# A change to a kernel

A Trainium2 kernel in Tile. Each change is traced through the code before it is run; then its result is given, and at the end why.

## The inputs

From the reference program:

~~~python
D_MODEL = 1024
BATCH = 1
SEQ = 256
DEPTH = 1
NSA_HEADS = 16
NSA_GROUPS = 4
NSA_HPG = NSA_HEADS // NSA_GROUPS
NSA_DK = 64
NSA_DV = 64
CMP_LEN = 32
CMP_STRIDE = 16
CMP_HIDDEN = 256
SEL_BLOCK = 64
SEL_TOPK = 16
WINDOW = 512
MLA_HEADS = 8
MLA_Q_RANK = 256
MLA_KV_RANK = 128
MLA_NOPE = 64
MLA_ROPE = 32
MLA_V = 128
ROPE_THETA = 10000.0
REL_BUCKETS = 32
REL_MAX_DIST = 128
D_FF = 2816
CONV_WIDTH = 3
Q_BLOCK = 128
RMS_EPS = 1e-6
NEG_INF = -1e30
IN_SPLITS = (
    ("nsa_q", NSA_HEADS * NSA_DK),
    ("k_cmp", NSA_GROUPS * NSA_DK),
    ("v_cmp", NSA_GROUPS * NSA_DV),
    ("k_slc", NSA_GROUPS * NSA_DK),
    ("v_slc", NSA_GROUPS * NSA_DV),
    ("k_win", NSA_GROUPS * NSA_DK),
    ("v_win", NSA_GROUPS * NSA_DV),
    ("nsa_gate", NSA_HEADS * 3),
    ("mla_cq", MLA_Q_RANK),
    ("mla_ckv", MLA_KV_RANK),
    ("mla_krope", MLA_ROPE),
    ("merge_a", D_MODEL),
    ("merge_b", D_MODEL),
)
IN_COLS = sum(w for _, w in IN_SPLITS)
~~~

The reference program's inputs, by name, type and shape:

~~~text
x: float32 [1, 256, 1024]
c: float32 [1, 1024]
positions: int32 [1, 256]
rel_bias_table: float32 [32, 16]
ada_w: float32 [1, 1024, 6144]
ada_b: float32 [1, 6144]
norm_mix_g: float32 [1, 1024]
w_in: float32 [1, 1024, 5072]
cmp_pos_k: float32 [1, 32, 64]
cmp_w1_k: float32 [1, 2048, 256]
cmp_w2_k: float32 [1, 256, 64]
cmp_pos_v: float32 [1, 32, 64]
cmp_w1_v: float32 [1, 2048, 256]
cmp_w2_v: float32 [1, 256, 64]
mla_q_norm_g: float32 [1, 256]
mla_w_uq: float32 [1, 256, 768]
mla_kv_norm_g: float32 [1, 128]
mla_w_ukv: float32 [1, 128, 1536]
w_o: float32 [1, 1024, 1024]
norm_ffn_g: float32 [1, 1024]
ffn_w_gate: float32 [1, 1024, 2816]
ffn_w_up: float32 [1, 1024, 2816]
ffn_conv_w: float32 [1, 3, 2816]
ffn_conv_b: float32 [1, 2816]
ffn_w_down: float32 [1, 2816, 1024]
final_norm_g: float32 [1024]
~~~

## The kernel

This version passes the check below.

~~~python
from contextlib import ExitStack
import numpy as np
import concourse.bass as bass
import concourse.tile as tile
from concourse import bacc, mybir
from concourse.bass_utils import run_bass_kernel_spmd
F32 = mybir.dt.float32
F32R = mybir.dt.float32r
I32 = mybir.dt.int32
AF = mybir.ActivationFunctionType
ALU = mybir.AluOpType
AX = mybir.AxisListType
S, D = 256, 1024
KT = D // 128
H, G, DK = 16, 4, 64
NC = 15
MH = 8
FT = 22
SCALE = 0.125
MSCALE = 96.0 ** -0.5
BIG = 1e30
EPS = 1e-6
C_ADAB, C_GMIX, C_GFFN, C_GFIN, C_QN, C_KVN, C_CW, C_CB, C_C, C_PK, C_PV = (
    0, 48, 56, 64, 72, 74, 75, 141, 163, 171, 187)
N_PAR = 203
C_ID, C_MASK, C_VM, C_ROWV, C_IF, C_SGN = 0, 128, 512, 520, 521, 522
N_CST = 523
N_A = 14
ADA_PE = (0,)
def body(tc, a, out, dbg=None):
    nc = tc.nc
    with ExitStack() as ctx:
        cp = ctx.enter_context(tc.tile_pool(name="cp", bufs=1))
        sp = ctx.enter_context(tc.tile_pool(name="sp", bufs=25))
        st = ctx.enter_context(tc.tile_pool(name="st", bufs=3))
        tp = ctx.enter_context(tc.tile_pool(name="tp", bufs=2))
        pa = ctx.enter_context(tc.tile_pool(name="pa", bufs=2, space=bass.MemoryType.PSUM))
        dp = ctx.enter_context(tc.tile_pool(name="dp", bufs=1, space=bass.MemoryType.DRAM))
        uid = [0]
        def nm(s):
            uid[0] += 1
            return f"{s}_{uid[0]}"
        def dump(name, ap):
            if dbg is not None and name in dbg:
                nc.sync.dma_start(dbg[name], ap)
        def s4(dt, shape=(128, 4, 256)):
            return sp.tile(list(shape), dt, tag="s4", name=nm("s4"))
        class Big:
            def __init__(self, dt):
                self.t = [s4(dt), s4(dt)]
            def __getitem__(self, i):
                p, k = i[0], i[1]
                return self.t[k // 4][(p, k % 4) + tuple(i[2:])]
        big = Big
        def l4(dt, shape):
            return tp.tile(list(shape), dt, tag="L", name=nm("L"), bufs=4)
        def t1(tag, dt=F32, shape=(128, 256), bufs=2):
            return tp.tile(list(shape), dt, tag=tag, name=nm(tag), bufs=bufs)
        def t4(shape, dt=F32):
            return tp.tile(list(shape), dt, tag="t4", name=nm("t4"), bufs=2)
        def bank(tag):
            return pa.tile([128, 512], F32, tag=tag, name=nm(tag), bufs={"lg": 2, "pt": 2, "mm": 2}.get(tag, 1))
        def free(ap, dims, off=0):
            return bass.AP(tensor=ap.tensor, offset=ap.offset + off, ap=[ap.ap[0]] + [list(d) for d in dims])
        chunks, pending = [], []
        def plan(src, cols, n=1):
            chunks.append((src, cols))
        def prefetch(n):
            while chunks and len(pending) < n:
                src, cols = chunks.pop(0)
                raw = st.tile([128, cols], F32, tag="raw", name=nm("raw"), bufs=4)
                nc.sync.dma_start(raw[:], src)
                hi = st.tile([128, cols], F32R, tag="hi", name=nm("hi"))
                lo = st.tile([128, cols], F32R, tag="lo", name=nm("lo"))
                nc.scalar.activation(hi[:], raw[:], AF.Copy)
                nc.vector.tensor_tensor(lo[:], raw[:], hi[:], ALU.subtract)
                pending.append((hi, lo))
        def nextw():
            prefetch(3)
            return pending.pop(0)
        for k in range(8):
            for c in range(2):
                plan(a["wA"][k, :, c * (N_A // 2) * 128:(c + 1) * (N_A // 2) * 128], N_A // 2 * 128)
        for t in range(8 - (N_A - 8)):
            plan(a["wq"][t], 1024)
        for k in range(8):
            plan(a["wvg"][k], 560)
        for kv in range(2):
            for c in range(4):
                plan(a["cw1"][kv, c], 1024)
        for i in range(3):
            plan(a["wc"][i], 1024)
        plan(a["wkr"], 512)
        for t in range(8):
            plan(a["wm"][0, t], 1024)
        plan(a["wuk"], 512)
        plan(a["wuq"][0], 1024)
        plan(a["wuq"][1], 1024)
        plan(a["wuv"], 1024)
        for t in range(8):
            plan(a["wm"][1, t], 1024)
        for t in range(8):
            plan(a["wo"][t], 1024)
        for f in range(FT):
            plan(a["wg"][f], 1024)
            plan(a["wu"][f], 1024)
            if f > 0:
                plan(a["wd"][f - 1], 1024)
        plan(a["wd"][FT - 1], 1024)
        def mm(o, l, r, start, stop, **kw):
            nc.tensor.matmul(o, l, r, start=start, stop=stop, **kw)
        def mm3(o, wh, wl, ah, al, start, stop, **kw):
            mm(o, wh, ah, start, False, **kw)
            mm(o, wh, al, False, False, **kw)
            mm(o, wl, ah, False, stop, **kw)
        posi = t1("mi", I32, bufs=3)
        nc.scalar.dma_start(posi[:], bass.AP(tensor=a["pos"].tensor, offset=a["pos"].offset, ap=[[0, 128], [1, 256]]))
        cst = cp.tile([128, N_CST], F32, name="cst")
        nc.scalar.dma_start(cst[:], a["cst"])
        par = cp.tile([128, N_PAR], F32, name="par")
        nc.sync.dma_start(par[:], a["par"])
        xT = big(F32)
        for i in range(2):
            nc.sync.dma_start(xT.t[i][:], a["xT"][:, 4 * i:4 * i + 4, :])
        tabx = cp.tile([33, 16], F32, name="tabx")
        nc.scalar.dma_start(tabx[0:32, :], a["tab"])
        oneh = t4([33, 384])
        nc.scalar.dma_start(oneh[:], a["oneh"])
        ident = cst[:, C_ID:C_ID + 128]
        ones = cp.tile([128, 128], F32, name="ones")
        nc.vector.memset(ones[:], 1.0)
        mhalf = cp.tile([128, 2], F32, name="mhalf")
        nc.vector.memset(mhalf[:], -0.5)
        w2k = cp.tile([128, 2, 2, 64], F32, name="w2k")
        w2v = cp.tile([128, 2, 64], F32, name="w2v")
        def rstd_of(tiles, width):
            ps = bank("ms")
            sqs = []
            for i, t in enumerate(tiles):
                sq = t1("sq")
                nc.scalar.activation(sq[:], t, AF.Square)
                for tt in range(2):
                    mm(ps[:, tt:tt + 1], sq[:, tt * 128:tt * 128 + 128], ones[:, 0:1],
                       i == 0 and tt == 0, i == len(tiles) - 1, skip_group_check=True)
            v = tp.tile([128, 4], F32, tag="rv", name=nm("rv"))
            nc.vector.tensor_scalar(v[:, 0:2], ps[:, 0:2], 1.0 / width, EPS, ALU.mult, ALU.add)
            nc.gpsimd.tensor_tensor(v[:, 2:4], v[:, 0:2], mhalf[:], ALU.pow)
            dg = t1("sq")
            for tt in range(2):
                nc.vector.tensor_scalar(dg[:, tt * 128:tt * 128 + 128], ident, v[:, 2 + tt:3 + tt], None, ALU.mult)
            pb = bank("ms")
            mm(pb[:, 0:256], ones[:], dg[:], True, True)
            return pb[:, 0:256]
        posf = t1("mi", bufs=3)
        nc.vector.tensor_copy(posf[:], posi[:])
        trig = cp.tile([128, 2, 256], F32, name="trig")
        ang = t1("mi", bufs=3)
        nc.vector.tensor_scalar(ang[:], posf[:], cst[:, C_IF:C_IF + 1], None, ALU.mult)
        MAGIC = 12582912.0
        PIC = 3.1415925
        t2pi = 2 * np.pi
        cws = []
        for bits in (6, 14, 22):
            c = np.floor(t2pi * 2.0 ** bits) / 2.0 ** bits
            cws.append(c)
            t2pi -= c
        cws.append(t2pi)
        for i, off in ((0, 0.25), (1, 0.0)):
            kk, rr = t1("mi", bufs=3), t1("mi", bufs=3)
            nc.vector.tensor_scalar(kk[:], ang[:], float(np.float32(1 / (2 * np.pi))), off, ALU.mult, ALU.add)
            nc.vector.tensor_scalar(kk[:], kk[:], MAGIC, None, ALU.add)
            nc.vector.tensor_scalar(kk[:], kk[:], -MAGIC, None, ALU.add)
            for n, c in enumerate(cws):
                nc.vector.scalar_tensor_tensor(rr[:], kk[:], -float(np.float32(c)), (ang if n == 0 else rr)[:],
                                               ALU.mult, ALU.add)
            if i == 0:
                nc.vector.tensor_scalar(rr[:], rr[:], float(np.float32(np.pi / 2)), None, ALU.add)
            nc.vector.tensor_scalar(rr[:], rr[:], PIC, -PIC, ALU.min, ALU.max)
            if i == 0:
                nc.scalar.activation(trig[:, 0, :], rr[:], AF.Sin)
            else:
                nc.scalar.activation(trig[:, 1, :], rr[:], AF.Sin, scale=cst[:, C_SGN:C_SGN + 1])
        nc.vector.memset(tabx[32:33, :], -BIG)
        psv = bank("ms")
        mm(psv[0:16, 0:384], tabx[:], oneh[:], True, True)
        vec = t4([16, 384])
        nc.vector.tensor_scalar(vec[:], psv[0:16, 0:384], -1.0, None, ALU.mult)
        vdr = dp.tile([16, 384], F32, name="vdr")
        nc.sync.dma_start(vdr[:], vec[:])
        cond = cp.tile([128, 8], F32, name="cond")
        cth = cp.tile([128, 8], F32, name="cth")
        nc.scalar.activation(cth[:], par[:, C_C:C_C + 8], AF.Tanh, scale=0.5)
        nc.vector.scalar_tensor_tensor(cond[:], cth[:], 1.0, par[:, C_C:C_C + 8], ALU.add, ALU.mult)
        nc.vector.tensor_scalar(cond[:], cond[:], 0.5, None, ALU.mult)
        rsp = rstd_of([xT[:, k, :] for k in range(8)], D)
        rst = t1("rst", bufs=1)
        nc.scalar.activation(rst[:], rsp, AF.Copy)
        rs = rst[:]
        mod = cp.tile([128, 48], F32, name="mod")
        hh, hl = big(F32R), big(F32R)
        accA = [bank(t) for t in ("lg", "lg", "pt", "pt", "o", "mm", "mm")]
        def accp(mt):
            return accA[mt // 2][:, (mt % 2) * 256:(mt % 2) * 256 + 256]
        def modulate(k):
            ads = []
            for c in range(2):
                if k % 3 < 2:
                    ad = l4(F32, [128, 4, 256])
                else:
                    ad = st.tile([128, 4, 256], F32, tag="ad", name=nm("ad"), bufs=2)
                nc.sync.dma_start(ad[:], a["adaA"][k, :, 4 * c:4 * c + 4, :])
                ads.append(ad)
            ps = bank("ms")
            if k in ADA_PE:
                for j in range(2):
                    for i in range(8):
                        mm(ps[:, j:j + 1], ads[i // 4][:, i % 4, j * 128:(j + 1) * 128], cond[:, i:i + 1],
                           i == 0, i == 7)
            else:
                acc = [t1("mg"), t1("mg")]
                for j in range(2):
                    nc.vector.tensor_scalar(acc[j][:], ads[j][:, 0, :], cond[:, 4 * j:4 * j + 1], None, ALU.mult)
                for i in range(1, 4):
                    for j in range(2):
                        nc.vector.scalar_tensor_tensor(acc[j][:], ads[j][:, i, :], cond[:, 4 * j + i:4 * j + i + 1],
                                                       acc[j][:], ALU.mult, ALU.add)
                for j in range(2):
                    for i in range(2):
                        mm(ps[:, j:j + 1], acc[i][:, j * 128:(j + 1) * 128], ones[:, 0:1], i == 0, i == 1)
            nc.vector.tensor_tensor(free(mod[:, k:k + 1], [[8, 2]]), ps[:, 0:2],
                                    free(par[:, C_ADAB + k:C_ADAB + k + 1], [[8, 2]]), ALU.add)
            am = tp.tile([128, 1], F32, tag="am", name=nm("am"))
            nc.vector.scalar_tensor_tensor(am[:], mod[:, 8 + k:9 + k], 1.0, par[:, C_GMIX + k:C_GMIX + k + 1],
                                           ALU.add, ALU.mult)
            hf = t1("hf")
            nc.vector.scalar_tensor_tensor(hf[:], xT[:, k, :], am[:], rs, ALU.mult, ALU.mult)
            nc.scalar.activation(hh[:, k, :], hf[:], AF.Identity, bias=mod[:, k:k + 1])
            nc.vector.scalar_tensor_tensor(hl[:, k, :], hf[:], mod[:, k:k + 1], hh[:, k, :], ALU.add, ALU.subtract)
        modulate(0)
        for k in range(8):
            prefetch(3)
            if k < 7:
                modulate(k + 1)
            for c in range(2):
                w = N_A // 2
                wh, wl = nextw()
                for m in range(w):
                    mt = c * w + m
                    sl = slice(m * 128, m * 128 + 128)
                    mm3(accp(mt), wh[:, sl], wl[:, sl], hh[:, k, :], hl[:, k, :], k == 0 and mt % 2 == 0, k == 7,
                        skip_group_check=True)
        BT = [[s4(F32) for _ in range(2)] for _ in range(2)]
        vd = vdr[:]
        for i in range(4):
            nc.sync.dma_start(BT[i // 2][i % 2][:], bass.AP(tensor=vd.tensor, offset=vd.offset + i * 4 * 384,
                                                              ap=[[1, 128], [384, 4], [1, 256]]))
        def bias_view(h, qt):
            b = BT[h // 8][h % 8 // 4][:, h % 4, :]
            return free(b, [[-1, 256]], 255) if qt else free(b, [[-1, 128]], 127)
        def bias_view_c(g, qt, n):
            return free(BT[g // 2][g % 2][:, 0, :], [[256, 4], [-16, n]], 224 if qt else 96)
        KST = [s4(F32R, (128, 2, 2, 256)) for _ in range(4)]
        QST = [s4(F32R) for _ in range(4)]
        QF = big(F32)
        def q_evac(t, ps):
            nc.scalar.activation(QF[:, t, :], ps, AF.Copy, scale=-SCALE)
            for j in range(2):
                h = 2 * t + j
                q = QST[h // 4][:, h % 4, :]
                src = QF[j * 64:j * 64 + 64, t, :]
                hi = q[j * 64:j * 64 + 64, :]
                lo = q[64 - j * 64:128 - j * 64, :]
                nc.scalar.activation(hi, src, AF.Copy)
                nc.vector.tensor_tensor(lo, src, hi, ALU.subtract)
        for t in range(2, 6):
            q_evac(t, accp(8 + t))
        Bst = []
        for kv in range(2):
            bf = t4([128, 16, 4, 15])
            pcol = C_PK if kv == 0 else C_PV
            for g in range(4):
                ps = accp(kv * 2 + g // 2)
                for p_ in range(2):
                    view = free(ps[(g % 2) * 64:(g % 2) * 64 + 64, :], [[2, 16], [16, 15]], p_)
                    pview = free(par[p_ * 64:p_ * 64 + 64, pcol:pcol + 16], [[1, 16], [0, 15]])
                    nc.vector.tensor_tensor(bf[p_ * 64:p_ * 64 + 64, :, g, :], view, pview, ALU.add)
            bfv = bf[:].rearrange("p m g c -> p m (g c)")
            bs = []
            for i in range(2):
                b = s4(F32R, (128, 8, 128))
                nc.gpsimd.memset(b[:].bitcast(F32), 0.0)
                nc.scalar.activation(b[:, :, 0:60], bfv[:, 8 * i:8 * i + 8], AF.Copy)
                nc.vector.tensor_tensor(b[:, :, 64:124], bfv[:, 8 * i:8 * i + 8], b[:, :, 0:60], ALU.subtract)
                bs.append(b)
            Bst.append(bs)
        for g in range(4):
            for br in range(2):
                ps = accp(4 + br * 2 + g // 2)[(g % 2) * 64:(g % 2) * 64 + 64, :]
                kt = KST[g]
                nc.scalar.activation(kt[0:64, 0, br, :], ps, AF.Copy)
                nc.vector.tensor_tensor(kt[0:64, 1, br, :], ps, kt[0:64, 0, br, :], ALU.subtract)
                nc.vector.tensor_copy(kt[64:128, :, br, :], kt[0:64, :, br, :])
        for t in range(2):
            q_evac(t, accp(8 + t))
        def proj(width=128):
            ps = bank("mm")
            wh, wl = nextw()
            for k in range(8):
                sl = slice(k * width, (k + 1) * width)
                mm3(ps[0:width, 0:256], wh[:, sl], wl[:, sl], hh[:, k, :], hl[:, k, :], k == 0, k == 7)
            return ps[0:width, 0:256]
        for t in range(6, 8):
            q_evac(t, proj())
        VST = s4(F32, (128, 2, 2, 4, 64))
        gate = cp.tile([128, 2, 48], F32, name="gate")
        vps = [bank(t) for t in ("lg", "lg", "pt", "pt")]
        for k in range(8):
            wh, wl = nextw()
            for tt in range(2):
                for c in range(2):
                    sl = slice(c * 280, (c + 1) * 280)
                    o = vps[tt * 2 + c][:, 0:280]
                    ts_ = slice(tt * 128, tt * 128 + 128)
                    mm(o, hh[:, k, ts_], wh[:, sl], k == 0, False)
                    mm(o, hl[:, k, ts_], wh[:, sl], False, False)
                    mm(o, hh[:, k, ts_], wl[:, sl], False, k == 7)
        for tt in range(2):
            for c in range(2):
                ps = vps[tt * 2 + c]
                nc.scalar.activation(VST[:, tt, c, :, :], ps[:, 0:256].rearrange("p (g d) -> p g d", g=4), AF.Copy)
                nc.scalar.activation(gate[:, tt, c * 24:(c + 1) * 24], ps[:, 256:280], AF.Tanh, scale=0.5)
        nc.vector.tensor_scalar(gate[:], gate[:], 0.5, 0.5, ALU.mult, ALU.add)
        for i in range(2):
            nc.sync.dma_start(w2k[:, :, i, :], a["w2k"])
        nc.sync.dma_start(w2v[:], a["w2v"])
        hid = []
        for kv in range(2):
            ps = bank("ms")
            for c in range(4):
                wh, wl = nextw()
                for m4 in range(4):
                    m = c * 4 + m4
                    sl = slice(m4 * 256, m4 * 256 + 256)
                    mm(ps[0:124, 0:256], Bst[kv][m // 8][:, m % 8, 0:124], wh[:, sl], m == 0, False)
                    mm(ps[0:124, 0:256], Bst[kv][m // 8][:, m % 8, 0:124], wl[:, sl], False, m == 15)
            hs = t1("mi", bufs=3)
            nc.scalar.activation(hs[0:60, :], ps[64:124, 0:256], AF.Copy)
            nc.vector.tensor_tensor(hs[0:60, :], ps[0:60, 0:256], hs[0:60, :], ALU.add)
            u = t1("mi", bufs=3)
            nc.vector.tensor_tensor(u[0:60, :], hs[0:60, :], hs[0:60, :], ALU.mult)
            nc.vector.tensor_scalar(u[0:60, :], u[0:60, :], 0.044715, 1.0, ALU.mult, ALU.add)
            nc.vector.tensor_tensor(u[0:60, :], u[0:60, :], hs[0:60, :], ALU.mult)
            nc.scalar.activation(u[0:60, :], u[0:60, :], AF.Tanh, scale=float(np.float32(np.sqrt(2 / np.pi))))
            nc.vector.scalar_tensor_tensor(hs[0:60, :], u[0:60, :], 1.0, hs[0:60, :], ALU.add, ALU.mult)
            pt = bank("pt")
            for i in range(2):
                nc.tensor.transpose(pt[:, i * 64:i * 64 + 60], hs[0:60, i * 128:(i + 1) * 128], ident[0:60, 0:60])
            hT = t1("hT", F32, (128, 2, 60))
            nc.scalar.activation(hT[:], pt[:, 0:128].rearrange("p (k c) -> p k c", k=2)[:, :, 0:60], AF.Copy,
                                 scale=0.5)
            hid.append(hT)
        KB = cp.tile([128, 4, 2, 15], F32, name="KB")
        nc.gpsimd.memset(KB[:], 0.0)
        ps = bank("ms")
        for k in range(2):
            mm(ps[:, 0:60], w2k[:, k, :, :].rearrange("p a d -> p (a d)"), hid[0][:, k, :], k == 0, k == 1)
        for j in range(2):
            nc.vector.tensor_copy(KB[j * 64:j * 64 + 64, :, j, :],
                                  ps[j * 64:j * 64 + 64, 0:60].rearrange("p (g c) -> p g c", g=4))
        hv = t4([128, 2, 4, 4, 16])
        nc.gpsimd.memset(hv[:], 0.0)
        for k in range(2):
            nc.vector.tensor_copy(hv[:, k, :, :, 0:15], free(hid[1][:, k, :], [[15, 4], [0, 4], [1, 15]]))
        VB = s4(F32, (128, 2, 8, 64))
        vmask = cst[:, C_VM:C_VM + 8]
        for i in range(2):
            ps = bank("ms")
            for k in range(2):
                mm(ps[:, 0:64], hv[:, k, 2 * i:2 * i + 2, :, :].rearrange("p g h c -> p (g h c)"), w2v[:, k, :],
                   k == 0, k == 1)
            nc.vector.tensor_tensor(VB[:, i], free(ps[:, 0:64], [[0, 8], [1, 64]]),
                                    free(vmask, [[1, 8], [0, 64]]), ALU.mult)
        Pc = cp.tile([128, 2, 256], F32, name="Pc")
        for qt in range(2):
            n = 15 if qt else 7
            ps = bank("ms")
            for t in range(8):
                mm(ps[:, t * 30:t * 30 + 30], QF[:, t, qt * 128:qt * 128 + 128],
                   KB[:, t // 2, :, :].rearrange("p a c -> p (a c)"), True, True)
            P = t1("mi", F32, (128, 16, 16), bufs=3)
            nc.gpsimd.memset(P[:], 0.0)
            Pn = P[:, :, 0:n]
            pv = ps[:, 0:240].rearrange("p (h c) -> p h c", h=16)
            for i in range(4):
                nc.vector.tensor_tensor(P[:, 4 * i:4 * i + 4, 0:n], pv[:, 4 * i:4 * i + 4, 0:n],
                                        bias_view_c(i, qt, n), ALU.add)
            zc = tp.tile([128, 2, 16], F32, tag="zc", name=nm("zc"))
            def bc(t):
                return free(t, [[1, 16], [0, n]])
            nc.vector.tensor_reduce(zc[:, 0, :], Pn, AX.X, ALU.min)
            nc.vector.tensor_tensor(Pn, Pn, bc(zc[:, 0, :]), ALU.subtract)
            nc.scalar.activation(Pn, Pn, AF.Exp, scale=-1.0)
            nc.vector.tensor_reduce(zc[:, 1, :], Pn, AX.X, ALU.add)
            nc.vector.reciprocal(zc[:, 1, :], zc[:, 1, :])
            nc.vector.tensor_tensor(zc[:, 1, :], zc[:, 1, :], gate[:, qt, 0:16], ALU.mult)
            if qt == 0:
                nc.vector.tensor_scalar(zc[:, 1, :], zc[:, 1, :], cst[:, C_ROWV:C_ROWV + 1], None, ALU.mult)
            nc.vector.tensor_tensor(Pn, Pn, bc(zc[:, 1, :]), ALU.mult)
            pt = bank("pt")
            for i in range(2):
                nc.tensor.transpose(pt[:, i * 128:i * 128 + 128],
                                    P[:, 8 * i:8 * i + 8, :].rearrange("p h c -> p (h c)"), ident)
            nc.scalar.activation(Pc[:, :, qt * 128:qt * 128 + 128],
                                 pt[:, 0:256].rearrange("p (i q) -> p i q", i=2), AF.Copy)
        CQ = s4(F32)
        for i in range(3):
            nc.scalar.activation(CQ[:, i, :], proj(), AF.Copy)
        pkr = proj(64)
        KR = CQ[:, 3, :]
        def rope(dst, pr, psw, cosv, sinv):
            tmp = t1("rp")
            n = pr.shape[0]
            nc.vector.tensor_tensor(dst, pr, cosv, ALU.mult)
            nc.vector.tensor_tensor(tmp[0:n, :], psw, sinv, ALU.mult)
            nc.vector.tensor_tensor(dst, dst, tmp[0:n, :], ALU.add)
        rope(KR[0:32, :], pkr[0:32, :], pkr[32:64, :], trig[0:32, 0, :], trig[32:64, 1, :])
        def ada_rest(q, chunks, state={}):
            for k in chunks:
                ad = st.tile([128, 1024], F32, tag="ad", name=nm("ad"), bufs=2)
                nc.sync.dma_start(ad[:], a["adaR"][q, k])
                if k == 0:
                    state["acc"] = t4([128, 1024])
                    nc.vector.tensor_scalar(state["acc"][:], ad[:], cond[:, 0:1], None, ALU.mult)
                else:
                    nc.vector.scalar_tensor_tensor(state["acc"][:], ad[:], cond[:, k:k + 1], state["acc"][:],
                                                   ALU.mult, ALU.add)
                if k == 7:
                    ps = bank("ms")
                    for j in range(8):
                        mm(ps[:, j:j + 1], state["acc"][:, j * 128:(j + 1) * 128], ones[:, 0:1], True, True)
                    o = 16 + 8 * q
                    nc.vector.tensor_tensor(mod[:, o:o + 8], ps[:, 0:8], par[:, C_ADAB + o:C_ADAB + o + 8], ALU.add)
        ON, TA = big(F32), big(F32)
        for t in range(8):
            g = t // 2
            O = bank("o")
            Ov = O[0:64, :].rearrange("p (j q) -> p j q", j=2)
            first = True
            for qt in range(2):
                nk = 128 * (qt + 1)
                qs = slice(qt * 128, qt * 128 + 128)
                L = l4(F32, [128, 2, 2, 256])
                sm = tp.tile([128, 16], F32, tag="sm", name=nm("sm"), bufs=4)
                for br in range(2):
                    lg = bank("lg")
                    for j in range(2):
                        h = 2 * t + j
                        i = br * 2 + j
                        lgj = lg[:, j * 256:j * 256 + 256]
                        q = QST[g][:, h % 4, qs]
                        mm(lgj, q, KST[g][:, 0, br, :], True, False)
                        mm(lgj, q, KST[g][:, 1, br, :], False, True)
                        nc.vector.tensor_tensor_reduce(
                            out=L[:, br, j, 0:nk], in0=lgj[:, 0:nk], in1=bias_view(h, qt), scale=1.0, scalar=3e38,
                            op0=ALU.add, op1=ALU.min, accum_out=sm[:, i:i + 1])
                        nc.scalar.activation(L[:, br, j, 0:nk], L[:, br, j, 0:nk], AF.Exp, scale=-1.0,
                                             bias=sm[:, i:i + 1], accum_out=sm[:, 4 + i:5 + i])
                nc.vector.reciprocal(sm[:, 8:12], sm[:, 4:8])
                nc.vector.tensor_tensor(sm[:, 12:16].rearrange("p (b j) -> p b j", b=2),
                                        sm[:, 8:12].rearrange("p (b j) -> p b j", b=2),
                                        free(gate[:, qt, 16 + 2 * t:17 + 2 * t], [[16, 2], [1, 2]]), ALU.mult)
                for br in range(2):
                    pt = bank("pt")
                    for j in range(2):
                        i = br * 2 + j
                        nc.vector.tensor_scalar(L[:, br, j, 0:nk], L[:, br, j, 0:nk], sm[:, 12 + i:13 + i], None,
                                                ALU.mult)
                        for kb in range(qt + 1):
                            nc.tensor.transpose(pt[:, (kb * 2 + j) * 128:(kb * 2 + j) * 128 + 128],
                                                L[:, br, j, kb * 128:kb * 128 + 128], ident)
                    PT = tp.tile([128, 2, 256], F32, tag="pt", name=nm("pt"), bufs=4)
                    nc.scalar.activation(PT[:, 0:qt + 1, :], pt[:, 0:nk * 2].rearrange("p (b q) -> p b q", b=qt + 1),
                                         AF.Copy)
                    for kb in range(qt + 1):
                        mm(Ov[:, :, qs], VST[:, kb, br, g, :], PT[:, kb, :].rearrange("p (j q) -> p j q", j=2),
                           first, False, skip_group_check=True)
                        first = False
            for j in range(2):
                h = 2 * t + j
                mm(Ov[:, j, :], VB[:, h // 8, h % 8, :], Pc[:, h // 8, :], False, j == 1, skip_group_check=True)
            for j in range(2):
                nc.scalar.activation(ON[j * 64:j * 64 + 64, t, :], Ov[:, j, :], AF.Copy)
        for t in range(8):
            nc.scalar.activation(TA[:, t, :], proj(), AF.Tanh, scale=0.5)
            nc.vector.scalar_tensor_tensor(ON[:, t, :], TA[:, t, :], 1.0, ON[:, t, :], ALU.add, ALU.mult)
        qr = rstd_of([CQ[:, 0, :], CQ[:, 1, :]], 256)
        CH, CL = s4(F32R, (128, 3, 256)), s4(F32R, (128, 3, 256))
        gq = tp.tile([128, 2], F32, tag="gq", name="gq", bufs=1)
        nc.vector.tensor_scalar(gq[:], par[:, C_QN:C_QN + 2], -MSCALE, None, ALU.mult)
        for i in range(2):
            nc.vector.scalar_tensor_tensor(CQ[:, i, :], CQ[:, i, :], gq[:, i:i + 1], qr, ALU.mult, ALU.mult)
        kr = rstd_of([CQ[:, 2, :]], 128)
        nc.vector.scalar_tensor_tensor(CQ[:, 2, :], CQ[:, 2, :], par[:, C_KVN:C_KVN + 1], kr, ALU.mult, ALU.mult)
        nc.scalar.activation(CH[:], CQ[:, 0:3, :], AF.Copy)
        nc.vector.tensor_tensor(CL[:], CQ[:, 0:3, :], CH[:], ALU.subtract)
        QM = [s4(F32, (96, 4, 256)) for _ in range(2)]
        KM = [s4(F32, (96, 4, 256)) for _ in range(2)]
        wh, wl = nextw()
        for i in range(2):
            nc.sync.dma_start(KM[i][64:96, :, :], free(KR[0:32, :], [[0, 4], [1, 256]]))
        for t in range(4):
            ps = bank("mm")
            sl = slice(t * 128, t * 128 + 128)
            mm3(ps[:, 0:256], wh[:, sl], wl[:, sl], CH[:, 2, :], CL[:, 2, :], True, True)
            for j in range(2):
                nc.scalar.activation(KM[t // 2][0:64, (t % 2) * 2 + j, :], ps[j * 64:j * 64 + 64, 0:256], AF.Copy)
        for i in range(2):
            wh, wl = nextw()
            ps = bank("mm")
            for c in range(2):
                for k in range(2):
                    sl = slice((4 + c * 2 + k - 4) * 128, (4 + c * 2 + k - 3) * 128)
                    mm3(ps[:, c * 256:c * 256 + 256], wh[:, sl], wl[:, sl], CH[:, k, :], CL[:, k, :], k == 0, k == 1)
            R = t1("rp")
            rope(R[:], ps[:, 0:256], ps[:, 256:512], trig[:, 0, :], trig[:, 1, :])
            for j in range(4):
                nc.sync.dma_start(QM[i][64:96, j, :], R[32 * j:32 * j + 32, :])
            for c in range(2):
                ps = bank("mm")
                for k in range(2):
                    sl = slice((4 + c * 2 + k) * 128, (5 + c * 2 + k) * 128)
                    mm3(ps[:, 0:256], wh[:, sl], wl[:, sl], CH[:, k, :], CL[:, k, :], k == 0, k == 1)
                for j in range(2):
                    nc.scalar.activation(QM[i][0:64, c * 2 + j, :], ps[j * 64:j * 64 + 64, 0:256], AF.Copy)
        Vm = [s4(F32, (128, 1024)) for _ in range(2)]
        wh, wl = nextw()
        for tt in range(2):
            for c in range(2):
                ps = bank("mm")
                sl = slice(c * 512, c * 512 + 512)
                ts_ = slice(tt * 128, tt * 128 + 128)
                mm(ps[:], CH[:, 2, ts_], wh[:, sl], True, False)
                mm(ps[:], CL[:, 2, ts_], wh[:, sl], False, False)
                mm(ps[:], CH[:, 2, ts_], wl[:, sl], False, True)
                nc.scalar.activation(Vm[tt][:, sl], ps[:], AF.Copy)
        maskq = cst[:, C_MASK:C_MASK + 384]
        YH, YL = big(F32R), big(F32R)
        for h in range(8):
            pt = bank("pt")
            L = l4(F32, [128, 2, 256])
            sm = tp.tile([128, 16], F32, tag="sm", name=nm("sm"), bufs=4)
            lg = bank("lg")
            for qt in range(2):
                nk = 128 * (qt + 1)
                lgq = lg[:, qt * 256:qt * 256 + nk]
                qs = slice(qt * 128, qt * 128 + 128)
                mm(lgq, QM[h // 4][:, h % 4, qs], KM[h // 4][:, h % 4, 0:nk], True, True)
                mv = maskq[:, 0:256] if qt else maskq[:, 128:256]
                nc.vector.tensor_tensor_reduce(
                    out=L[:, qt, 0:nk], in0=lgq, in1=mv, scale=1.0, scalar=3e38,
                    op0=ALU.add, op1=ALU.min, accum_out=sm[:, qt:qt + 1])
                nc.scalar.activation(L[:, qt, 0:nk], L[:, qt, 0:nk], AF.Exp, scale=-1.0,
                                     bias=sm[:, qt:qt + 1], accum_out=sm[:, 2 + qt:3 + qt])
            nc.vector.reciprocal(sm[:, 4:6], sm[:, 2:4])
            for qt in range(2):
                nk = 128 * (qt + 1)
                nc.vector.tensor_scalar(L[:, qt, 0:nk], L[:, qt, 0:nk], sm[:, 4 + qt:5 + qt], None, ALU.mult)
                for kb in range(qt + 1):
                    col = kb * 256 + qt * 128
                    nc.tensor.transpose(pt[:, col:col + 128], L[:, qt, kb * 128:kb * 128 + 128], ident)
            PT = tp.tile([128, 2, 256], F32, tag="pt", name=nm("pt"), bufs=4)
            nc.scalar.activation(PT[:, 0, :], pt[:, 0:256], AF.Copy)
            nc.scalar.activation(PT[:, 1, 128:256], pt[:, 384:512], AF.Copy)
            tb = t1("mg")
            nc.scalar.activation(tb[:], proj(), AF.Tanh, scale=0.5)
            po = bank("o")
            vs = slice(h * 128, h * 128 + 128)
            mm(po[:, 0:256], Vm[0][:, vs], PT[:, 0, :], True, False)
            mm(po[:, 128:256], Vm[1][:, vs], PT[:, 1, 128:256], False, True)
            nc.vector.scalar_tensor_tensor(tb[:], tb[:], 1.0, po[:, 0:256], ALU.add, ALU.mult)
            nc.vector.tensor_tensor(ON[:, h, :], ON[:, h, :], tb[:], ALU.add)
            nc.scalar.activation(YH[:, h, :], ON[:, h, :], AF.Copy)
            nc.vector.tensor_tensor(YL[:, h, :], ON[:, h, :], YH[:, h, :], ALU.subtract)
        for q in range(3):
            ada_rest(q, range(8))
        nc.vector.tensor_scalar(mod[:, 16:24], mod[:, 16:24], 0.5, None, ALU.mult)
        af = cp.tile([128, 8], F32, name="af")
        nc.vector.scalar_tensor_tensor(af[:], mod[:, 32:40], 1.0, par[:, C_GFFN:C_GFFN + 8], ALU.add, ALU.mult)
        x1 = big(F32)
        for i in range(2):
            nc.sync.dma_start(x1.t[i][:], a["xT"][:, 4 * i:4 * i + 4, :])
        for t in range(8):
            wh, wl = nextw()
            ps = bank("mm")
            for k in range(8):
                sl = slice(k * 128, k * 128 + 128)
                mm3(ps[:, 0:256], wh[:, sl], wl[:, sl], YH[:, k, :], YL[:, k, :], k == 0, k == 7)
            nc.vector.scalar_tensor_tensor(x1[:, t, :], ps[:, 0:256], mod[:, 16 + t:17 + t], x1[:, t, :],
                                           ALU.mult, ALU.add)
        rs = rstd_of([x1[:, k, :] for k in range(8)], D)
        h2h, h2l = big(F32R), big(F32R)
        for k in range(8):
            hf = t1("hf")
            nc.vector.tensor_tensor(hf[:], x1[:, k, :], rs, ALU.mult)
            nc.vector.tensor_scalar(hf[:], hf[:], af[:, k:k + 1], mod[:, 24 + k:25 + k], ALU.mult, ALU.add)
            nc.scalar.activation(h2h[:, k, :], hf[:], AF.Copy)
            nc.vector.tensor_tensor(h2l[:, k, :], hf[:], h2h[:, k, :], ALU.subtract)
        dn = [bank(t) for t in ("lg", "lg", "pt", "pt")]
        def down(f, zh, zl):
            dh, dl = nextw()
            for t in range(8):
                o = dn[t // 2][:, (t % 2) * 256:(t % 2) * 256 + 256]
                sl = slice(t * 128, t * 128 + 128)
                mm3(o, dh[:, sl], dl[:, sl], zh[:], zl[:], f == 0 and t % 2 == 0, f == FT - 1,
                    skip_group_check=True)
        pend = None
        for f in range(FT):
            gh, gl = nextw()
            pg = bank("mm")[:, 0:256]
            for k in range(8):
                sl = slice(k * 128, k * 128 + 128)
                mm3(pg, gh[:, sl], gl[:, sl], h2h[:, k, :], h2l[:, k, :], k == 0, k == 7)
            uh, ul = nextw()
            pu = bank("o" if f % 2 else "ms")[:, 0:256]
            for k in range(8):
                sl = slice(k * 128, k * 128 + 128)
                mm3(pu, uh[:, sl], ul[:, sl], h2h[:, k, :], h2l[:, k, :], k == 0, k == 7)
            gc, th = t1("hf"), t1("mg")
            cw_ = [par[:, C_CW + 3 * f + i:C_CW + 3 * f + i + 1] for i in range(3)]
            nc.scalar.activation(gc[:], pg, AF.Identity, scale=cw_[2], bias=par[:, C_CB + f:C_CB + f + 1])
            nc.vector.scalar_tensor_tensor(gc[:, 1:256], pg[:, 0:255], cw_[1], gc[:, 1:256], ALU.mult, ALU.add)
            nc.vector.scalar_tensor_tensor(gc[:, 2:256], pg[:, 0:254], cw_[0], gc[:, 2:256], ALU.mult, ALU.add)
            nc.scalar.activation(th[:], gc[:], AF.Tanh, scale=0.5)
            nc.vector.scalar_tensor_tensor(gc[:], th[:], 1.0, gc[:], ALU.add, ALU.mult)
            nc.vector.tensor_tensor(gc[:], pu, gc[:], ALU.mult)
            zh, zl = t1("zh", F32R), t1("zl", F32R)
            nc.scalar.activation(zh[:], gc[:], AF.Copy)
            nc.vector.tensor_tensor(zl[:], gc[:], zh[:], ALU.subtract)
            if pend is not None:
                down(*pend)
            pend = (f, zh, zl)
            if f < 8:
                ada_rest(3, [f])
        down(*pend)
        nc.vector.tensor_scalar(mod[:, 40:48], mod[:, 40:48], 0.5, None, ALU.mult)
        for t in range(8):
            o = dn[t // 2][:, (t % 2) * 256:(t % 2) * 256 + 256]
            nc.vector.scalar_tensor_tensor(x1[:, t, :], o, mod[:, 40 + t:41 + t], x1[:, t, :], ALU.mult, ALU.add)
        rs = rstd_of([x1[:, k, :] for k in range(8)], D)
        for k in range(8):
            nc.vector.scalar_tensor_tensor(x1[:, k, :], x1[:, k, :], par[:, C_GFIN + k:C_GFIN + k + 1], rs,
                                           ALU.mult, ALU.mult)
            nc.sync.dma_start(out[:, k, :], x1[:, k, :])
def _consts():
    c = np.zeros((128, N_CST), np.float32)
    p = np.arange(128)
    c[:, C_ID:C_ID + 128] = np.eye(128, dtype=np.float32)
    c[:, C_MASK:C_MASK + 384] = np.where(np.arange(384)[None, :] > 128 + p[:, None], BIG, 0.0)
    c[:, C_VM:C_VM + 8] = (p[:, None] // 16 == np.arange(8)[None, :])
    c[:, C_ROWV] = p >= 31
    inv = np.float32(10000.0) ** (-np.arange(0, 32, 2, dtype=np.float32) / np.float32(32))
    c[:, C_IF] = inv[p % 16]
    c[:, C_SGN] = np.where(p % 32 < 16, -1.0, 1.0)
    one = np.zeros((33, 384), np.float32)
    d = np.arange(384) - 127
    n = np.maximum(d, 0)
    ratio = np.log(np.maximum(n, 16).astype(np.float32) / np.float32(16)) / np.float32(np.log(8.0))
    large = np.minimum(16 + (ratio * np.float32(16)).astype(np.int32), 31)
    b = np.where(n < 16, n, large)
    b = np.where(d < 0, 32, b)
    one[b, np.arange(384)] = 1.0
    return c, one
def layout(inputs):
    f = {k: np.asarray(v) for k, v in inputs.items()}
    def C(x):
        return np.ascontiguousarray(x)
    r = {}
    r["xT"] = C(f["x"][0].T.reshape(8, 128, S).transpose(1, 0, 2))
    r["pos"] = C(f["positions"].reshape(1, S))
    r["tab"] = C(f["rel_bias_table"])
    def colv(v):
        return v.reshape(-1, 128).T
    cw = f["ffn_conv_w"][0].reshape(3, FT, 128).transpose(2, 1, 0).reshape(128, 66)
    def posl(v):
        return v[0].reshape(16, 128).T
    r["par"] = C(np.concatenate([
        colv(f["ada_b"][0]), colv(f["norm_mix_g"][0]), colv(f["norm_ffn_g"][0]), colv(f["final_norm_g"]),
        colv(f["mla_q_norm_g"][0]), colv(f["mla_kv_norm_g"][0]), cw, colv(f["ffn_conv_b"][0]), colv(f["c"][0]),
        posl(f["cmp_pos_k"]), posl(f["cmp_pos_v"])], axis=1))
    ada = f["ada_w"][0].reshape(8, 128, 6, 8, 128)
    r["adaA"] = C(ada[:, :, 0:2].transpose(3, 1, 0, 2, 4).reshape(8, 128, 8, 256))
    r["adaR"] = C(f["ada_w"][0].reshape(8, 128, 6, 1024)[:, :, 2:].transpose(2, 0, 1, 3))
    w = f["w_in"][0]
    o = np.cumsum([0, 1024, 256, 256, 256, 256, 256, 256, 48, 256, 128, 32, 1024, 1024])
    part = [w[:, o[i]:o[i + 1]] for i in range(13)]
    q, kc, vc, ks, vs, kw, vw, gt, cq, ckv, kr, ma, mb = part
    r["wA"] = C(np.concatenate([kc, vc, ks, kw, q[:, :768]], axis=1).reshape(8, 128, 1792))
    def mtiles(m, width=128):
        n = m.shape[1] // width
        kt = m.shape[0] // 128
        return C(m.reshape(kt, 128, n, width).transpose(2, 1, 0, 3).reshape(n, 128, kt * width))
    r["wq"] = mtiles(q[:, 768:])
    gates = gt.reshape(1024, 16, 3).transpose(0, 2, 1).reshape(1024, 48)
    vg = np.concatenate([vs, gates[:, :24], vw, gates[:, 24:]], axis=1)
    r["wvg"] = C(vg.reshape(8, 128, 560))
    r["wc"] = mtiles(np.concatenate([cq, ckv], axis=1))
    r["wkr"] = mtiles(np.concatenate([kr, kr[:, 16:], kr[:, :16]], axis=1), 64)[0]
    r["wm"] = C(np.stack([mtiles(ma), mtiles(mb)]))
    r["cw1"] = C(np.stack([f[n][0].reshape(4, 4, 128, 256).transpose(0, 2, 1, 3).reshape(4, 128, 1024)
                           for n in ("cmp_w1_k", "cmp_w1_v")]))
    r["w2k"] = C(f["cmp_w2_k"][0].reshape(2, 128, 64).transpose(1, 0, 2))
    r["w2v"] = C(f["cmp_w2_v"][0].reshape(2, 128, 64).transpose(1, 0, 2))
    uq = f["mla_w_uq"][0].reshape(256, 8, 96)
    rope = uq[:, :, 64:]
    swap = np.concatenate([uq[:, :, 80:], uq[:, :, 64:80]], axis=2)
    wuq = []
    for i in range(2):
        hs = slice(4 * i, 4 * i + 4)
        m = np.concatenate([rope[:, hs].reshape(256, 128), swap[:, hs].reshape(256, 128),
                            uq[:, hs, :64].reshape(256, 256)], axis=1)
        wuq.append(m.reshape(2, 128, 4, 128).transpose(1, 2, 0, 3).reshape(128, 1024))
    r["wuq"] = C(np.stack(wuq))
    ukv = f["mla_w_ukv"][0].reshape(128, 8, 192)
    r["wuk"] = C(ukv[:, :, :64].reshape(128, 512))
    r["wuv"] = C(ukv[:, :, 64:].reshape(128, 1024))
    r["wo"] = mtiles(f["w_o"][0])
    r["wg"] = mtiles(f["ffn_w_gate"][0])
    r["wu"] = mtiles(f["ffn_w_up"][0])
    r["wd"] = C(f["ffn_w_down"][0].reshape(FT, 128, 1024))
    r["cst"], r["oneh"] = _consts()
    return r
def build(arrays, dbg=()):
    nc = bacc.Bacc("TRN2", target_bir_lowering=False, num_devices=1)
    args = {n: nc.dram_tensor("in_" + n, v.shape, mybir.dt.from_np(v.dtype), kind="ExternalInput").ap()
            for n, v in arrays.items()}
    out = nc.dram_tensor("out", (128, 8, S), F32, kind="ExternalOutput").ap()
    d = {n: nc.dram_tensor("dbg_" + n, (128, 8, S), F32, kind="ExternalOutput").ap() for n in dbg}
    with tile.TileContext(nc) as tc:
        body(tc, args, out, d)
    return nc
def kernel(**inputs):
    arrays = layout(inputs)
    nc = build(arrays)
    r = run_bass_kernel_spmd(nc, [{"in_" + n: v for n, v in arrays.items()}], core_ids=[0])
    o = r.results[0]["out"]
    return np.ascontiguousarray(o.transpose(1, 0, 2).reshape(D, S).T).reshape(1, S, D)
~~~

## The check

Each version is built for the chip and then run in the instruction-level simulator with its race detector on. The run must end, and the outputs must be finite and agree with the reference within bounds. A version can fail by a data race, a semaphore race, a deadlock, NaN or inf, wrong values, a read of memory that it has not written, or a refusal by the build. The simulator fills memory that was never written with NaN and refuses most reads of bytes that still belong to an earlier tile. Tile gives a tile its slot at its first write; tiles of one tag take their slots in the order in which the code first writes them, while other ready work may be reordered; a deadlock over slots is found when the kernel is built. The race detector takes semaphore waits and drains, with what follows from them, as order. Queue order serves between TensorE's matmuls and transposes, except in the row-tile case below; on another engine it does not order a compute instruction's write after an earlier compute instruction's read, whatever the distance. It also counts as data races, when nothing orders them, two engines on one PSUM bank and 32-partition quadrant, reads included; two matmuls from different row tiles of one tiling mode into one bank and quadrant; and two Pool instructions in which different Q7 cores both read or both write the same 16 partitions, the cores being counted from each operand's start partition. A wait on an engine's compute instruction covers its earlier compute instructions. Most reads of SBUF or PSUM bytes last written under another tensor's name are refused, padding included.

## Change 1, to the kernel above

~~~diff
--- before.py
+++ after.py
@@ -27,6 +27,7 @@
 N_CST = 523
 N_A = 14
 ADA_PE = (0,)
+WARM = 10
 def body(tc, a, out, dbg=None):
     nc = tc.nc
     with ExitStack() as ctx:
@@ -113,92 +114,101 @@
             mm(o, wh, ah, start, False, **kw)
             mm(o, wh, al, False, False, **kw)
             mm(o, wl, ah, False, stop, **kw)
-        posi = t1("mi", I32, bufs=3)
-        nc.scalar.dma_start(posi[:], bass.AP(tensor=a["pos"].tensor, offset=a["pos"].offset, ap=[[0, 128], [1, 256]]))
-        cst = cp.tile([128, N_CST], F32, name="cst")
-        nc.scalar.dma_start(cst[:], a["cst"])
-        par = cp.tile([128, N_PAR], F32, name="par")
-        nc.sync.dma_start(par[:], a["par"])
-        xT = big(F32)
-        for i in range(2):
-            nc.sync.dma_start(xT.t[i][:], a["xT"][:, 4 * i:4 * i + 4, :])
-        tabx = cp.tile([33, 16], F32, name="tabx")
-        nc.scalar.dma_start(tabx[0:32, :], a["tab"])
-        oneh = t4([33, 384])
-        nc.scalar.dma_start(oneh[:], a["oneh"])
-        ident = cst[:, C_ID:C_ID + 128]
         ones = cp.tile([128, 128], F32, name="ones")
         nc.vector.memset(ones[:], 1.0)
+        xT = big(F32)
+        par = cp.tile([128, N_PAR], F32, name="par")
+        cst = cp.tile([128, N_CST], F32, name="cst")
+        ident = cst[:, C_ID:C_ID + 128]
+        for i in range(4):
+            nc.sync.dma_start(xT.t[i // 2][:, i % 2 * 2:i % 2 * 2 + 2, :], a["xT"][:, 2 * i:2 * i + 2, :])
+            if i == 1:
+                nc.sync.dma_start(par[:], a["par"])
+        nc.sync.dma_start(ident, a["cst"][:, C_ID:C_ID + 128])
+        warm = bank("ms")
+        for i in range(WARM):
+            mm(warm[:, 0:128], ones[:], ones[:], True, True)
+        cth = cp.tile([128, 8], F32, name="cth")
+        nc.scalar.activation(cth[:], ones[:, 0:8], AF.Tanh)
         mhalf = cp.tile([128, 2], F32, name="mhalf")
         nc.vector.memset(mhalf[:], -0.5)
         w2k = cp.tile([128, 2, 2, 64], F32, name="w2k")
         w2v = cp.tile([128, 2, 64], F32, name="w2v")
-        def rstd_of(tiles, width):
+        def rstd_of(tiles, width, pair=False):
             ps = bank("ms")
-            sqs = []
-            for i, t in enumerate(tiles):
+            n = 2 if pair else 1
+            for i in range(0, len(tiles), n):
                 sq = t1("sq")
-                nc.scalar.activation(sq[:], t, AF.Square)
+                nc.scalar.activation(sq[:], tiles[i], AF.Square)
+                if pair:
+                    sq2 = t1("hf")
+                    nc.vector.tensor_tensor(sq2[:], tiles[i + 1], tiles[i + 1], ALU.mult)
+                    nc.vector.tensor_tensor(sq[:], sq[:], sq2[:], ALU.add)
                 for tt in range(2):
                     mm(ps[:, tt:tt + 1], sq[:, tt * 128:tt * 128 + 128], ones[:, 0:1],
-                       i == 0 and tt == 0, i == len(tiles) - 1, skip_group_check=True)
+                       i == 0 and tt == 0, i == len(tiles) - n, skip_group_check=True)
             v = tp.tile([128, 4], F32, tag="rv", name=nm("rv"))
             nc.vector.tensor_scalar(v[:, 0:2], ps[:, 0:2], 1.0 / width, EPS, ALU.mult, ALU.add)
             nc.gpsimd.tensor_tensor(v[:, 2:4], v[:, 0:2], mhalf[:], ALU.pow)
             dg = t1("sq")
             for tt in range(2):
                 nc.vector.tensor_scalar(dg[:, tt * 128:tt * 128 + 128], ident, v[:, 2 + tt:3 + tt], None, ALU.mult)
-            pb = bank("ms")
+            pb = bank("mm" if pair else "ms")
             mm(pb[:, 0:256], ones[:], dg[:], True, True)
             return pb[:, 0:256]
-        posf = t1("mi", bufs=3)
-        nc.vector.tensor_copy(posf[:], posi[:])
-        trig = cp.tile([128, 2, 256], F32, name="trig")
-        ang = t1("mi", bufs=3)
-        nc.vector.tensor_scalar(ang[:], posf[:], cst[:, C_IF:C_IF + 1], None, ALU.mult)
-        MAGIC = 12582912.0
-        PIC = 3.1415925
-        t2pi = 2 * np.pi
-        cws = []
-        for bits in (6, 14, 22):
-            c = np.floor(t2pi * 2.0 ** bits) / 2.0 ** bits
-            cws.append(c)
-            t2pi -= c
-        cws.append(t2pi)
-        for i, off in ((0, 0.25), (1, 0.0)):
-            kk, rr = t1("mi", bufs=3), t1("mi", bufs=3)
-            nc.vector.tensor_scalar(kk[:], ang[:], float(np.float32(1 / (2 * np.pi))), off, ALU.mult, ALU.add)
-            nc.vector.tensor_scalar(kk[:], kk[:], MAGIC, None, ALU.add)
-            nc.vector.tensor_scalar(kk[:], kk[:], -MAGIC, None, ALU.add)
-            for n, c in enumerate(cws):
-                nc.vector.scalar_tensor_tensor(rr[:], kk[:], -float(np.float32(c)), (ang if n == 0 else rr)[:],
-                                               ALU.mult, ALU.add)
-            if i == 0:
-                nc.vector.tensor_scalar(rr[:], rr[:], float(np.float32(np.pi / 2)), None, ALU.add)
-            nc.vector.tensor_scalar(rr[:], rr[:], PIC, -PIC, ALU.min, ALU.max)
-            if i == 0:
-                nc.scalar.activation(trig[:, 0, :], rr[:], AF.Sin)
-            else:
-                nc.scalar.activation(trig[:, 1, :], rr[:], AF.Sin, scale=cst[:, C_SGN:C_SGN + 1])
-        nc.vector.memset(tabx[32:33, :], -BIG)
-        psv = bank("ms")
-        mm(psv[0:16, 0:384], tabx[:], oneh[:], True, True)
-        vec = t4([16, 384])
-        nc.vector.tensor_scalar(vec[:], psv[0:16, 0:384], -1.0, None, ALU.mult)
-        vdr = dp.tile([16, 384], F32, name="vdr")
-        nc.sync.dma_start(vdr[:], vec[:])
         cond = cp.tile([128, 8], F32, name="cond")
-        cth = cp.tile([128, 8], F32, name="cth")
         nc.scalar.activation(cth[:], par[:, C_C:C_C + 8], AF.Tanh, scale=0.5)
         nc.vector.scalar_tensor_tensor(cond[:], cth[:], 1.0, par[:, C_C:C_C + 8], ALU.add, ALU.mult)
         nc.vector.tensor_scalar(cond[:], cond[:], 0.5, None, ALU.mult)
-        rsp = rstd_of([xT[:, k, :] for k in range(8)], D)
+        rsp = rstd_of([xT[:, k, :] for k in range(8)], D, True)
         rst = t1("rst", bufs=1)
         nc.scalar.activation(rst[:], rsp, AF.Copy)
-        rs = rst[:]
+        trig = cp.tile([128, 2, 256], F32, name="trig")
+        vdr = dp.tile([16, 384], F32, name="vdr")
+        def tables():
+            posi = t1("mi", I32, bufs=3)
+            nc.sync.dma_start(posi[:], bass.AP(tensor=a["pos"].tensor, offset=a["pos"].offset, ap=[[0, 128], [1, 256]]))
+            nc.sync.dma_start(cst[:, 128:], a["cst"][:, 128:])
+            posf = t1("mi", bufs=3)
+            nc.vector.tensor_copy(posf[:], posi[:])
+            ang = t1("mi", bufs=3)
+            nc.vector.tensor_scalar(ang[:], posf[:], cst[:, C_IF:C_IF + 1], None, ALU.mult)
+            MAGIC = 12582912.0
+            PIC = 3.1415925
+            t2pi = 2 * np.pi
+            cws = []
+            for bits in (6, 14, 22):
+                c = np.floor(t2pi * 2.0 ** bits) / 2.0 ** bits
+                cws.append(c)
+                t2pi -= c
+            cws.append(t2pi)
+            for i, off in ((0, 0.25), (1, 0.0)):
+                kk, rr = t1("mi", bufs=3), t1("mi", bufs=3)
+                nc.vector.tensor_scalar(kk[:], ang[:], float(np.float32(1 / (2 * np.pi))), off, ALU.mult, ALU.add)
+                nc.vector.tensor_scalar(kk[:], kk[:], MAGIC, None, ALU.add)
+                nc.vector.tensor_scalar(kk[:], kk[:], -MAGIC, None, ALU.add)
+                for n, c in enumerate(cws):
+                    nc.vector.scalar_tensor_tensor(rr[:], kk[:], -float(np.float32(c)), (ang if n == 0 else rr)[:],
+                                                   ALU.mult, ALU.add)
+                if i == 0:
+                    nc.vector.tensor_scalar(rr[:], rr[:], float(np.float32(np.pi / 2)), None, ALU.add)
+                nc.vector.tensor_scalar(rr[:], rr[:], PIC, -PIC, ALU.min, ALU.max)
+                if i == 0:
+                    nc.scalar.activation(trig[:, 0, :], rr[:], AF.Sin)
+                else:
+                    nc.scalar.activation(trig[:, 1, :], rr[:], AF.Sin, scale=cst[:, C_SGN:C_SGN + 1])
+            tabx = cp.tile([33, 16], F32, name="tabx")
+            nc.sync.dma_start(tabx[0:32, :], a["tab"])
+            oneh = t4([33, 384])
+            nc.sync.dma_start(oneh[:], a["oneh"])
+            nc.vector.memset(tabx[32:33, :], -BIG)
+            psv = bank("ms")
+            mm(psv[0:16, 0:384], tabx[:], oneh[:], True, True)
+            vec = t4([16, 384])
+            nc.vector.tensor_scalar(vec[:], psv[0:16, 0:384], -1.0, None, ALU.mult)
+            nc.sync.dma_start(vdr[:], vec[:])
         mod = cp.tile([128, 48], F32, name="mod")
         hh, hl = big(F32R), big(F32R)
-        accA = [bank(t) for t in ("lg", "lg", "pt", "pt", "o", "mm", "mm")]
         def accp(mt):
             return accA[mt // 2][:, (mt % 2) * 256:(mt % 2) * 256 + 256]
         def modulate(k):
@@ -233,14 +243,18 @@
             nc.vector.scalar_tensor_tensor(am[:], mod[:, 8 + k:9 + k], 1.0, par[:, C_GMIX + k:C_GMIX + k + 1],
                                            ALU.add, ALU.mult)
             hf = t1("hf")
-            nc.vector.scalar_tensor_tensor(hf[:], xT[:, k, :], am[:], rs, ALU.mult, ALU.mult)
+            nc.vector.scalar_tensor_tensor(hf[:], xT[:, k, :], am[:], rst[:] if k else rsp, ALU.mult, ALU.mult)
             nc.scalar.activation(hh[:, k, :], hf[:], AF.Identity, bias=mod[:, k:k + 1])
             nc.vector.scalar_tensor_tensor(hl[:, k, :], hf[:], mod[:, k:k + 1], hh[:, k, :], ALU.add, ALU.subtract)
         modulate(0)
+        accA = [bank(t) for t in ("lg", "lg", "pt", "pt", "o", "mm", "mm")]
+        prefetch(2)
         for k in range(8):
-            prefetch(3)
             if k < 7:
                 modulate(k + 1)
+            if k == 1:
+                tables()
+            prefetch(3)
             for c in range(2):
                 w = N_A // 2
                 wh, wl = nextw()
~~~

### Trace

**Step 1. The hunks in order.**
- `WARM = 10` is a new module constant.
- Opening: `posi`, `tabx`, `oneh` and the bulk of `cst` leave the top. `ones` is set first. `xT` arrives in four DMAs on sync, `par` after the second, and only `ident` (columns 0..127 of `cst`) is loaded. Ten matmuls go into a `warm` tile of PSUM tag "ms". `cth` gets an early Tanh of `ones`.
- `rstd_of` gains `pair`: two tiles per trip, a new "hf" tile `sq2`, and `pb` in tag "mm" instead of "ms".
- Trig, bias vector and `vdr` work moves into `tables()`, with its DMAs on sync. `rs = rst[:]` goes.
- `modulate` reads `rst[:] if k else rsp`.
- `accA` is made after `modulate(0)`. `prefetch(2)` precedes the loop, `tables()` runs at k == 1, and `prefetch(3)` follows `modulate(k + 1)`.

**Step 2. Do the split loads cover the bytes read?**
The target is `xT.t[i // 2][:, i % 2 * 2:i % 2 * 2 + 2, :]`. For i=0, t[0] planes 0..1 come from source 0..1; i=1, t[0] 2..3 from 2..3; i=2, t[1] 0..1 from 4..5; i=3, t[1] 2..3 from 6..7. All eight planes match.

For `cst`, `ident` is columns 0..127, and `cst[:, 128:]` takes 128..522, which is 395 columns on both sides. C_IF=521 and C_SGN=522 are read inside `tables()` after that DMA. C_MASK, C_VM and C_ROWV are read only after the loop. `rstd_of` needs `ident` alone from `cst`, and that was issued before. `par` is issued before `cth` and `cond` read it.

**Step 3. The warm matmuls.**
`mm(warm[:, 0:128], ones[:], ones[:], True, True)` has M=128, N=128, 512 bytes per partition, within one bank, all fp32 in SBUF. `ones` is written by the memset in the line group above. Nothing reads `warm`. Does its state harm the next user of "ms"? The next is `ps` in `rstd_of`, whose first matmul has start true at i=0, tt=0. As the Trainium skill's PSUM page states, that clears the bits of the whole bank over the quadrants written, here all four. Column 1 at tt=1 then finds clear bits and overwrites. All writers are TensorE in one row tile, so queue order serves. The slot frees after the tenth matmul, so `ps` can have it.

**Step 4. The early Tanh on `cth`.**
It writes [128, 8] from `ones[:, 0:8]`. The second activation rewrites all 8 columns before `cond` reads them. It is a write-after-write on ScalarE within one tile, which Tile tracks as a dependency. The values of the first write reach nobody.

**Step 5. `rstd_of` with `pair`.**
i takes 0, 2, 4, 6. Trip 0: `sq` = x0², `sq2` = x1², sum in `sq`, two matmuls, start only at tt=0. Trip 4: planes 4 and 5, both flags false. Trip 6: planes 6 and 7, stop since 6 == 8 - 2. All eight squares enter, with `width` D unchanged.

Later calls use the default: n=1, range(0, len), stop at len - 1, the former flags. Slots: "sq" has 2 and "hf" has 2; each `sq2` dies at the add and each `sq` after its matmuls, all before the next reuse in code order. `dg` is a fifth "sq" tile and waits for the third's matmuls, already issued.

**Step 6. `pb` in "mm": can the slots lock up?**
Two "mm" slots exist. `pb` is accessed by its matmul, the `rst` copy, and the `hf` line of `modulate(0)`. The next "mm" first writes are accA[5] (mt 10) and accA[6] (mt 12) in the k=0 pass. If accA[6] must wait for `pb`, the wait is for a VectorE read in `modulate(0)`. That read needs `am`, hence `mod`, hence the matmuls of `modulate(0)` into "ms", all earlier in code than any accA matmul. Nothing that releases `pb` waits on accA, so the suspected cycle is absent. For k≥1 `modulate` takes `rst[:]`, so `pb` has no later reader.

"ms" runs warm, ps, modulate(0), modulate(1), modulate(2), psv, modulate(3); each tile's last access precedes the next first write.

**Step 7. Two engines on the `pb` bank.**
`nc.scalar.activation(rst[:], rsp, AF.Copy)` on ScalarE and the k=0 `hf` line on VectorE both read one bank, all quadrants, with no data dependency between them. Unordered, that would be a collision, reads included. Both accesses go through one PSUM tile, and Tile serialises any same-bank pair of two engines within a tensor. That orders the pair. Legality of the VectorE read: in0 `xT` in SBUF, `am` a pointer scalar, one PSUM tensor input, which the PSUM page allows.

**Step 8. Names and closures.**
`accp` and `modulate` look up `accA`, `rst`, `rsp` at call time. `modulate(0)` does not use `accA`, and `rst` and `rsp` exist. The removed `rs` is reassigned before each later use. `tables()` assigns `n`, `c`, `t2pi` and `tabx` locally; `trig` and `vdr` are made outside. Nothing after reads `posi`, `ang`, `vec` or `psv`.

**Step 9. `tables()` in the loop.**
"mi" with 3 slots: posi, posf, ang fill them. kk0 takes posi's after the cast, rr0 posf's after `ang`. kk1 waits for kk0's last read, rr1 for the cosine Sin; `ang` stays until rr1's first multiply-add. All of this is in code order.

The `vdr` DMA on sync waits for `vec`, then `psv`, whose matmul may queue behind the k=0 matmuls and `modulate(2)`. Their weights and `ad` loads were issued earlier on sync, so no cycle arises. `vdr` is written before the `BT` loads read it, `trig` before `rope`. `tabx` rows 0..31 and row 32 are both written before the matmul with K=33.

**Step 10. Prefetch order.**
After `prefetch(2)`, two are pending. At k=0, `prefetch(3)` makes three; c=0 pops chunk 0, and c=1 tops up with chunk 3, whose "hi" slot waits for chunk 0's matmuls, already issued. At k=1 pending is 2, `modulate(2)` comes first, then chunk 4 waits for chunk 1's matmuls. At k=7 no `modulate` runs. Pops remain first-in, first-out, so weights match their k and c. "L" serves modulate 0 and 1 with four slots, then 3 reuses them after their reads.

**Step 11. Weighing.**
No fault was found. No tag got larger tiles, so space does not grow. The riskiest new access is the double read of `rsp` in its "mm" bank; Tile's same-bank serialisation within a tensor closes it, and the release before accA's matmuls follows code order. A small residue lies in builder behaviour on partial tile loads. The forecast is a pass.

Verdict before the run: it passes the check (chance of passing: 90 in 100).

### Result

The version passed the check.

## Why change 1 passed

A near version deadlocked:

~~~text
DeadlockException: Deadlock detected!
Tile ms_30_162 (needed by I-163, InstMatmult from kernel.py::112) is waiting for a slot of tag 'ms' of pool 'pa' (bufs=1); all of that tag's slots are held by ms_15_140.
Tile hi_50_253 (needed by I-255, InstActivation from kernel.py::76) is waiting for a slot of tag 'hi' of pool 'st' (bufs=3); all of that tag's slots are held by hi_34_188, hi_37_194, hi_47_226.
Tile mg_55_283 (needed by I-285, InstTensorScalarPtr from kernel.py::233) is waiting for a slot of tag 'mg' of pool 'tp' (bufs=2); all of that tag's slots are held by mg_42_203, mg_43_204.
[cut]
~~~

From that version to this one:

~~~diff
--- before.py
+++ after.py
@@ -154,5 +154,5 @@
             for tt in range(2):
                 nc.vector.tensor_scalar(dg[:, tt * 128:tt * 128 + 128], ident, v[:, 2 + tt:3 + tt], None, ALU.mult)
-            pb = bank("ms")
+            pb = bank("mm" if pair else "ms")
             mm(pb[:, 0:256], ones[:], dg[:], True, True)
             return pb[:, 0:256]
@@ -210,5 +210,4 @@
         mod = cp.tile([128, 48], F32, name="mod")
         hh, hl = big(F32R), big(F32R)
-        accA = [bank(t) for t in ("lg", "lg", "pt", "pt", "o", "mm", "mm")]
         def accp(mt):
             return accA[mt // 2][:, (mt % 2) * 256:(mt % 2) * 256 + 256]
@@ -249,4 +248,5 @@
             nc.vector.scalar_tensor_tensor(hl[:, k, :], hf[:], mod[:, k:k + 1], hh[:, k, :], ALU.add, ALU.subtract)
         modulate(0)
+        accA = [bank(t) for t in ("lg", "lg", "pt", "pt", "o", "mm", "mm")]
         prefetch(2)
         for k in range(8):
~~~

The easiest place to break is the new read `rst[:] if k else rsp`: `modulate(0)` now reads `pb` itself, not the `rst` copy. That keeps `pb` alive across `ps = bank("ms")` inside `modulate(0)`, and tag "ms" has one slot. Had `pb` sat there, the `modulate(0)` matmuls would need its slot, its release would need the `hf` line, and `hf` needs `am`, which needs `mod`, which needs those matmuls. `pb = bank("mm" if pair else "ms")` breaks the ring. In "mm" the only later waiter is an `accA` tile, written after `modulate(0)`, and no releaser of `pb` depends on it.

The near run shows that ring. `ms_30_162`, needed by matmul I-163, waits while `ms_15_140` holds the only slot (bufs=1); counted by the numbers that `nm` hands out, these are the `modulate(0)` tile and `pb`. The "hi" and "mg" lines are likely work backed up behind it. The deciding line is `pb = bank("ms")`; the other difference, the place of the `accA` list, moves no first write, and a tile gets its slot only there.

The starting kernel also put `pb` in "ms", but `rs = rst[:]` made the copy its last reader, so it was freed before `modulate(0)`.

The deciding rule, from the code and the message: a tile whose last reader depends on the next tile of a one-slot tag cannot share that tag.

The trace in hindsight. Step 6 decided it: it follows the release of `pb` through `am`, `mod` and the matmuls into "ms", and finds nothing there waiting on `accA`. It did not spell out that "ms" itself would have closed the ring, though its chain contains every link. Step 11 left a guess, "builder behaviour on partial tile loads"; the pass settles it for this build and simulator. The pass also agrees with step 7 on the two readers of the `pb` bank and with step 9 on the `mi` slots. A run on a chip: not run.

To carry over. When a change reads a PSUM tile directly where a copy was read before, follow the tile's life to its new last reader, and check that this reader does not depend on a later tile of the same tag when the tag has only one slot.
